# Hybrid attention and mLSTM block followed by two modulated attention-convolution layers

A Trainium2 kernel in raw Bass, and a series of changes to it. Each change is traced through the code, then its result is given.

The sync engine streams weight chunks of up to four 128-row tiles through the three-slot ring `raw`; the scalar engine writes a rounded copy to `hi`, the vector engine writes the remainder to `lo`, and the tensor engine sums the products into pairs of `mm` banks that alternate by group. The semaphores `raw_loaded`, `hi_done`, `lo_done` and `mm_done` order that ring, and `group_free0` and `group_free1` release the bank pairs. The banks `pa` and `pv` hold norm sums, scores, head outputs and modulation columns, each with a `bank..._full` and a `bank..._free` count. The four mLSTM heads share two-slot buffers such as `emA`, `sM` and `hmA`, indexed by `h % 2` and handed between the scalar and vector engines by counted semaphores. Reads after writes on one engine are mostly fenced by `settle`, which waits for the last count that the engine posted through its `Own`.

## The inputs

The reference program's inputs, by name, type and shape:

~~~text
x: float32 [1, 256, 1024]
positions: int32 [1, 256]
g_mix_pre: float32 [1, 1024]
w_in: float32 [1, 1024, 3080]
b_igate: float32 [1, 4]
b_fgate: float32 [1, 4]
g_mlstm_out: float32 [1, 512]
w_out: float32 [1, 1024, 1024]
g_mix_post: float32 [1, 1024]
g_mlp_pre: float32 [1, 1024]
w_up: float32 [1, 1024, 4096]
w_down: float32 [1, 4096, 1024]
g_mlp_post: float32 [1, 1024]
c_2: float32 [1, 1024]
positions_2: int32 [1, 256]
ada_w_2: float32 [2, 1024, 6144]
ada_b_2: float32 [2, 6144]
norm1_g_2: float32 [2, 1024]
w_in_2: float32 [2, 1024, 4608]
lambda_q1_2: float32 [2, 64]
lambda_k1_2: float32 [2, 64]
lambda_q2_2: float32 [2, 64]
lambda_k2_2: float32 [2, 64]
subln_g_2: float32 [2, 128]
w_attn_o_2: float32 [2, 512, 1024]
dw_conv_w_2: float32 [2, 31, 1, 512]
dw_conv_b_2: float32 [2, 512]
conv_ln_g_2: float32 [2, 512]
conv_ln_b_2: float32 [2, 512]
w_conv_o_2: float32 [2, 512, 1024]
w_out_2: float32 [2, 1024, 1024]
norm2_g_2: float32 [2, 1024]
w_ffn_in_2: float32 [2, 1024, 5632]
w_ffn_out_2: float32 [2, 2816, 1024]
final_g_2: float32 [1024]
~~~

## The kernel

This version passes the check below. Parts that the changes do not touch are left out, as marked.

~~~python
from contextlib import ExitStack
import numpy as np
import concourse.bass as bass
from concourse import mybir
F32 = mybir.dt.float32
F32R = mybir.dt.float32r
I32 = mybir.dt.int32
ALU = mybir.AluOpType
ACT = mybir.ActivationFunctionType
AX = mybir.AxisListType
P = 128
S = 256
TT = S // P
D = 1024
KD = D // P
GF = 512
GT = GF // P
CK = 4
RING = 3
LEAD = 2
EPS = 1e-6
EPS_SUB = 1e-5
QK = 64
SCALE = QK ** -0.5
ATTN_HEADS = 4
FAR = 3e38
FAR_EXP = 41.0
TAPS_AT_IN = (5, 8, 8, 8, 8, 0, 8, 0)
TAPS_IN_UNIT = (8, 8, 8, 8, 8, 8, 14, 14)
UNITS = 8
TAPS = 31
WARM = 4
MH = 4
F0 = 32
LAYERS = 2
MODS = 48
ADA_W = D
ADA_T = ADA_W // P
ADA_GROUPS = MODS // ADA_T
ADA_RING = 3
ADA_P = KD
LAMBDA_INIT = [0.8 - 0.6 * float(np.exp(-0.3 * l)) for l in range(LAYERS)]
MAGIC = 1.5 * 2.0 ** 23
TWO_PI = (6.28125, 0.0019350051879882812, 3.0199157663446332e-07)
PI = float(np.float32(np.pi))
BEFORE_PI = 3.1415925
C_ID, C_ROT, C_ONE = 0, P, 2 * P
C_ADD, C_UP, C_FREQ = 3 * P, 6 * P, 9 * P
C_ALL = 9 * P + 1
# ... lines 50 to 71 left out
class Tally:
    def __init__(self):
        self.n = {}
    def __call__(self, name, by=1):
        self.n[name] = self.n.get(name, 0) + by
        return self.n[name]
    def seen(self, name):
        return self.n.get(name, 0)
class Own:
    def __init__(self, eng, sem, steps):
        self.eng, self.sem, self.steps, self.n, self.last = eng, sem, steps, Tally(), None
    def __call__(self, ins, name=None, value=None):
        name = name or self.steps
        ins.then_inc(self.sem(name), 1)
        self.last = name, value or self.n(name)
        return self.last[1]
    def settle(self):
        self.eng.wait_ge(self.sem(self.last[0]), self.last[1])
def plan(t):
    chunks, groups = [], {}
    def group(name, w, cols, tiles, start=0):
        _, ids = groups.setdefault(name, (len(groups), []))
        for k in range(start, tiles, CK):
# ... lines 95 to 100 left out
            ids.append(len(chunks))
            chunks.append((nk, parts))
    w = t["w_in"][0]
    for n in range(6):
# ... lines 105 to 108 left out
    for n in range(8):
        group(("up", n), t["w_up"][0], [(n * GF, GF)], KD)
    for n in range(2):
        group(("down", n), t["w_down"][0], [(n * GF, GF)], 32)
    for l in range(LAYERS):
        w = t["w_in_2"][l]
        for n in (3, 4, 0, 1, 2, 5, 6, 7, 8):
            group((l, "in", n), w, [((n + 3) * 256, 256), ((n + 5) * 256, 256)] if n in (3, 4) else [(n * GF, GF)], KD)
        for branch, w_o in (("attn", t["w_attn_o_2"][l]), ("conv", t["w_conv_o_2"][l])):
            for n in range(2):
                group((l, branch, n), w_o, [(n * GF, GF)], GT)
        for start in (0, CK):
            for n in range(2):
                group((l, "out", n), t["w_out_2"][l], [(n * GF, GF)], start + CK, start)
        for n in range(11):
            group((l, "ffn", n), t["w_ffn_in_2"][l], [(n * 256, 256), (2816 + n * 256, 256)], KD)
        for n in range(2):
            group((l, "down", n), t["w_ffn_out_2"][l], [(n * GF, GF)], 22)
    return chunks, groups
def two_blocks(nc, t, consts, out):
    chunks, groups = plan(t)
    NCH = len(chunks)
    first = {name: ids[0] for name, (_, ids) in groups.items()}
    pieces = LAYERS * ADA_GROUPS * ADA_P
    stages = [(range(groups[("out", 0)][1][1], first[(0, "in", 3)]), 5, lambda c: 1.0 if c < first[("down", 0)] else 1.15)]
    for l, after_ffn in ((0, 6), (1, 1)):
        stages.append((range(first[(l, "ffn", 0)], first[(1, "in", 3)] if l == 0 else first[(1, "down", 0)]), after_ffn,
                       lambda c: 1.0 if c < first[(0, "down", 0)] else 0.9))
    ada_pos, ada_at = [], {}
    for window, count, share in stages:
        until = np.cumsum([share(c) for c in window[:-2]])
        for j in range(count * ADA_P):
            ada_pos.append(window[int(np.searchsorted(until, (j + 0.5) / (count * ADA_P) * until[-1]))])
            if j % ADA_P == ADA_P - 1:
                ada_at[ada_pos[-1] + 1] = divmod(len(ada_pos) // ADA_P - 1, ADA_GROUPS)
    pack, srcs = {}, [
        ("g_mix_pre", t["g_mix_pre"][0], KD), ("g_mlstm", t["g_mlstm_out"][0], MH), ("g_mix_post", t["g_mix_post"][0], KD),
        ("g_mlp_pre", t["g_mlp_pre"][0], KD), ("g_mlp_post", t["g_mlp_post"][0], KD), ("c", t["c_2"][0], KD),
        ("final", t["final_g_2"], KD)]
    for l in range(LAYERS):
        srcs += [(("norm1", l), t["norm1_g_2"][l], KD), (("norm2", l), t["norm2_g_2"][l], KD), (("subln", l), t["subln_g_2"][l], 1),
                 (("convb", l), t["dw_conv_b_2"][l], GT), (("lng", l), t["conv_ln_g_2"][l], GT), (("lnb", l), t["conv_ln_b_2"][l], GT)]
    NROW = 0
# ... lines 152 to 154 left out
    NMOD = LAYERS * MODS
    landed, count = [], [0] * RING
    for c, (nk, parts) in enumerate(chunks):
        count[c % RING] += 16 * len(parts)
        landed.append(count[c % RING])
    whole = [False] * NCH
    for name, (_, ids) in groups.items():
# ... lines 162 to 164 left out
    with ExitStack() as ctx:
        def sb(name, shape, dt=F32, on=ctx):
            return on.enter_context(nc.sbuf_tensor(name, shape, dt))
        def ps(name, shape):
            return ctx.enter_context(nc.psum_tensor(name, shape, F32))
        sems = {}
        def sem(name):
            if name not in sems:
                sems[name] = nc.alloc_semaphore(name)
            return sems[name]
        gate_rows_dram = nc.dram_tensor("gate_rows_dram", [MH, 2 * S], F32).ap()
# ... lines 176 to 257 left out
        ones = cst[:, C_ONE:C_ONE + P]
        def pcols(name):
            at, _, tiles = pack[name]
            return parT[:, at:at + tiles]
        def banks(name):
            g = groups[name][0]
            return mm[:, 2 * (g % 2):2 * (g % 2) + 2, :]
        def tile_of(src, f):
            return src[:, f // 2, (f % 2) * S:(f % 2) * S + S]
        def freed(name):
            g = groups[name][0]
            return f"group_free{g % 2}", g // 2 + 1
        ahead_of_norm = [("out", 1), ("down", 1)] + [(l, stage, 1) for l in range(LAYERS) for stage in ("out", "down")]
        todoA = [(("in", 2), 1)] + [(("in", g), j) for g in (3, 4, 5) for j in range(2)]
        def todoB(l):
            return [((l, "in", g), j) for g in (5, 6, 7, 8) for j in range(2)]
        def out_chunks(l):
            return sorted(groups[(l, "out", 0)][1] + groups[(l, "out", 1)][1])
        filled, heads_at, sums_at, squares_at = Tally(), [], [], []
        block = ctx.enter_context(nc.Block())
        @block.sync
        def _(sp):
            sp.dma_start(cst[:, 0:C_ADD], consts[:, 0:C_ADD]).then_inc(sem("squares_loaded"), 16)
            for half in range(2):
                f = slice(half * D // 2, (half + 1) * D // 2)
                for tt in range(TT):
                    sp.dma_start(xin[:, tt, f], t["x"][0, tt * P:tt * P + P, f]).then_inc(sem(f"x_loaded{half}"), 16)
            sp.dma_start(posi[0:1, 0:S], t["positions"]).then_inc(sem("pos_loaded"), 16)
            sp.dma_start(posi[0:1, S:2 * S], t["positions_2"]).then_inc(sem("pos_loaded"), 16)
            j = 0
            for c, (nk, parts) in enumerate(chunks):
                while j < pieces and ada_pos[j] + 3 == c:
                    i, k = j // ADA_P, j % ADA_P
                    if j >= ADA_RING:
                        sp.wait_ge(sem("ada_used"), j - ADA_RING + 1)
                    src = t["ada_w_2"][i // ADA_GROUPS, k * P:(k + 1) * P, i % ADA_GROUPS * ADA_W:(i % ADA_GROUPS + 1) * ADA_W]
                    sp.dma_start(ada_raw[:, j % ADA_RING, :], src).then_inc(sem(f"ada_loaded{j % ADA_RING}"), 16)
                    j += 1
                if c >= RING:
                    if whole[c - RING]:
                        sp.wait_ge(sem("mm_done"), c - RING + 1)
                    else:
                        sp.wait_ge(sem("lo_done"), int(splits[c - RING]))
                if c == 2:
                    sp.dma_start(cst[:, C_ADD:], consts[:, C_ADD:]).then_inc(sem("const_loaded"), 16)
                for at, w, src in parts:
                    sp.dma_start(raw[:, c % RING, 0:nk, at:at + w], src).then_inc(sem(f"raw_loaded{c % RING}"), 16)
            for i in range(4):
                kh, tt = i // TT, i % TT
                sp.wait_ge(sem(f"out_ready{kh}"), tt + 1)
                f = slice(kh * GF, kh * GF + GF)
                sp.dma_start(out[0, tt * P:tt * P + P, f], outt[:, tt, f]).then_inc(sem("stored"), 16)
            sp.wait_ge(sem("stored"), 64)
        @block.tensor
        def _(pe):
# ... lines 313 to 319 left out
            def full(ins, i):
                ins.then_inc(sem(f"bank{i}_full"), 1)
                filled(i)
            def wait(name, by=1):
                pe.wait_ge(sem(name), n(name, by))
# ... lines 325 to 348 left out
            def chunk(name, j, *acts, token_major=False, ready=None, per=1):
                g, ids = groups[name]
                c = ids[j]
                nk = chunks[c][0]
                begin(name, j)
                b0 = 2 * (g % 2)
                for kk in range(nk):
                    k = CK * j + kk
                    if ready == "norm_ready":
                        wait("norm_hi_ready")
                        tile_products(b0, c % RING, kk, k, range(GT), acts, False, (0, 1))
                        wait("norm_ready")
                        ins = tile_products(b0, c % RING, kk, k, range(GT), acts, j == len(ids) - 1 and kk == nk - 1, (2,))
                        continue
                    if ready and k % per == 0:
                        wait(ready)
                    ends = j == len(ids) - 1 and kk == nk - 1
                    if token_major:
                        for tt in range(TT):
                            tok = slice(tt * P, tt * P + P)
                            for i, (w, a) in enumerate(products(c % RING, acts)):
                                ins = pe.matmul(mm[:, b0 + tt, :], a[:, k, tok], w[:, kk, :], start=(k == 0 and i == 0),
                                                stop=(ends and i == 2), skip_group_check=True)
                    elif not (name in ahead_of_norm and j == len(ids) - 1):
                        ins = tile_products(b0, c % RING, kk, k, range(GT), acts, ends)
                if name in ahead_of_norm and j == len(ids) - 1:
                    for tiles, done in (((0, 1), "half_done"), ((2, 3), None)):
                        for kk in range(nk):
                            ins = tile_products(b0, c % RING, kk, CK * j + kk, tiles, acts, kk == nk - 1)
                        if done:
                            ins.then_inc(sem(done), 1)
                ins.then_inc(sem("mm_done"), 1)
                if c in ada_at:
                    l, q = ada_at[c]
                    i = l * ADA_GROUPS + q
                    pe.wait_ge(sem("ada_used"), (i + 1) * ADA_P)
                    b = bank(2)
                    for f in range(ADA_T):
                        ins = pe.matmul(b[:, f:f + 1], ada_acc[:, i % 2, f * P:(f + 1) * P], ones[:, 0:1], start=(f == 0), stop=True,
                                        skip_group_check=True)
                    full(ins, 2)
            def product(name, *acts, **kw):
                for j in range(len(groups[name][1])):
                    chunk(name, j, *acts, **kw)
            def sum_squares():
                bank("a")
                for pair in range(KD // 2):
                    wait("sq_ready")
                    for k in (2 * pair, 2 * pair + 1):
                        ins = pe.matmul(pa[:, 0:S], ones, sq[:, k, :], start=(k == 0), stop=(k == KD - 1))
                full(ins, "a")
            def sum_squares_late(last=((6,), (7,))):
# ... lines 401 to 405 left out
                for tiles in ((4, 5),) + last:
                    wait("sq_ready")
                    for k in tiles:
                        ins = pe.matmul(pa[:, 0:S], ones, sq[:, k, :], start=False, stop=(k == KD - 1))
                full(ins, "a")
            def keep_warm():
                if n.seen("bank1"):
                    pe.wait_ge(sem("bank1_free"), n.seen("bank1"))
                for _ in range(WARM):
                    pe.matmul(pv[1][:, 0:S], ident, cst[:, C_ID:C_ID + S], start=True, stop=True)
# ... lines 416 to 443 left out
            def head_squares():
                wait("hsq_ready")
                full(pe.matmul(bank("a")[:, 0:S], ones, sq[:, 0, :], start=True, stop=True), "a")
# ... lines 447 to 471 left out
            chunk(("in", 1), 0, act_hi, act_lo)
            pe.wait_ge(sem(freed(("in", 0))[0]), freed(("in", 0))[1])
            rope(qk1, "q")
            chunk(("in", 1), 1, act_hi, act_lo)
            pe.wait_ge(sem(freed(("in", 1))[0]), freed(("in", 1))[1])
            rope(qk1, "k")
            chunk(("in", 2), 0, act_hi, act_lo, token_major=True)
# ... lines 479 to 487 left out
            def m_scores(h):
                b = bank(0)
                r = slice(QK * (h % 2), QK * (h % 2) + QK)
                q, k = mqk[r, h // 2, :], mqk[r, 2 + h // 2, :]
                pe.matmul(b[:, 0:S], k[:, 0:P], q, start=True, stop=True)
                full(pe.matmul(b[:, S:3 * P], k[:, P:S], q[:, P:S], start=True, stop=True), 0)
# ... lines 494 to 503 left out
            def out_pieces(half, ks):
                name = ("out", half)
                g, ids = groups[name]
                for k in ks:
                    j, kk = divmod(k, CK)
                    if kk == 0:
                        begin(name, j)
                    if half == 0:
                        wait("act_ready")
                    ins = tile_products(2 * (g % 2), ids[j] % RING, kk, k, range(GT), ((att_hi, att_lo), (act_hi, act_lo))[j], k == KD - 1)
                    if kk == CK - 1:
                        ins.then_inc(sem("mm_done"), 1)
            for i in range(UNITS):
                if i < len(todoA):
                    name, j = todoA[i]
                    chunk(name, j, act_hi, act_lo, token_major=name in (("in", 2), ("in", 4)))
                if i + 1 < UNITS:
                    scores(qk1, i + 1)
                else:
                    out_pieces(0, (0, 1))
                    for g in (3, 4):
                        pe.wait_ge(sem(freed(("in", g))[0]), freed(("in", g))[1])
                    m_scores(0)
                turn(pA[:, i % 2, :])
                u = i - 1
                if u == 0:
                    pe.wait_ge(sem(freed(("in", 2))[0]), freed(("in", 2))[1])
                if u >= 0:
                    apply_v(ptA[:, u % 2, :], v1, u * QK, QK, QK * (u % 2), u % 2 == 1)
                if i == 3:
                    wait("gate_rows_ready")
                    b = bank(0)
                    for tt in range(TT):
                        ins = pe.transpose(b[:, 4 * tt:4 * tt + 4], gate[:, 5, tt * P:tt * P + P], ident[0:4, 0:4])
                    full(ins, 0)
            out_pieces(1, (0,))
            u = UNITS - 1
            apply_v(ptA[:, u % 2, :], v1, u * QK, QK, QK * (u % 2), True)
            out_pieces(0, (2,))
            for h, (half, ks) in enumerate(((1, (1,)), (0, (3,)), (1, (2,)), (1, (3,)))):
                m_sums(h)
                if h + 1 < MH:
                    m_scores(h + 1)
                out_pieces(half, ks)
                head_squares()
                squares_at.append(filled.seen("a"))
            out_pieces(0, (4, 5, 6, 7))
            chunk(("out", 1), 1, act_hi, act_lo)
            for late in (True, False):
                if late:
                    sum_squares_late(((6, 7),))
                else:
                    sum_squares()
                keep_warm()
            for g in range(8):
                product(("up", g), act_hi, act_lo, ready="norm_ready" if g == 0 else None)
            product(("down", 0), u_hi, u_lo, ready="u_ready", per=4)
            product(("down", 1), u_hi, u_lo)
            for late in (True, False):
                if late:
                    sum_squares_late(((6, 7),))
                else:
                    sum_squares()
                keep_warm()
            for l in range(LAYERS):
                product((l, "in", 3), act_hi, act_lo, ready="norm_ready")
                for g in (4, 0):
                    product((l, "in", g), act_hi, act_lo)
                chunk((l, "in", 1), 0, act_hi, act_lo)
                pe.wait_ge(sem(freed((l, "in", 0))[0]), freed((l, "in", 0))[1])
                rope(qk2, "q")
                chunk((l, "in", 1), 1, act_hi, act_lo)
                chunk((l, "in", 2), 0, act_hi, act_lo, token_major=True)
                pe.wait_ge(sem(freed((l, "in", 1))[0]), freed((l, "in", 1))[1])
                rope(qk2, "k")
                chunk((l, "in", 2), 1, act_hi, act_lo, token_major=True)
                wait("rope_done", 4)
                scores(qk2, 0)
# ... lines 582 to 597 left out
                for i in range(UNITS):
# ... lines 599 to 601 left out
                    if i % 2 == 0 and i >= 2:
                        if i == 2:
                            pe.wait_ge(sem(freed((l, "in", 2))[0]), freed((l, "in", 2))[1])
                        apply_v(ptB, v2, (i // 2 - 1) * P, P, 0, True)
                        heads_at.append(filled.seen(2))
# ... lines 607 to 652 left out
            for tiles in ((0, 1), (4, 5), (6,), (7,)):
                if tiles != (0, 1):
                    wait("sq_ready")
                for k in tiles:
                    for tt in range(TT):
# ... lines 658 to 662 left out
        def _(act):
            a = Own(act, sem, "act_step")
            n = Tally()
            def wait(name, by=1):
                act.wait_ge(sem(name), n(name, by))
            def full(i):
                wait(f"bank{i}_full")
                return pa if i == "a" else pv[i]
            def split(c):
                if c >= NCH or whole[c]:
                    return
                act.wait_ge(sem(f"raw_loaded{c % RING}"), landed[c])
                if c >= RING:
                    act.wait_ge(sem("mm_done"), c - RING + 1)
                nk = chunks[c][0]
                a(act.activation(hi[:, c % RING, 0:nk, :], raw[:, c % RING, 0:nk, :], ACT.Copy), "hi_done")
            def steps(name):
                for c in groups[name][1]:
                    split(c + LEAD)
            def complete(name):
                act.wait_ge(sem("mm_done"), groups[name][1][-1] + 1)
                return banks(name)
            def evacuate(name, dst, func=ACT.Copy, scale=1.0):
                a(act.activation(dst, complete(name), func, scale=scale), *freed(name))
            loaded = [None]
            def log_tables():
                if loaded[0] != "log":
                    act.preload_act_table_set("natural_log_exp_and_others")
                loaded[0] = "log"
            def exp_tables():
                if loaded[0] != "exp":
                    act.preload_act_table_set("exp_and_others")
                loaded[0] = "exp"
            def other(func):
                loaded[0] = None
                return func
            def rstd_from(width, eps, slot, n=S, i="a"):
                log_tables()
                b = full(i)
                a(act.activation(rstd[:, slot, 0:n], b[:, 0:n], ACT.Ln, scale=1.0 / width, bias=small[:, eps:eps + 1]), f"bank{i}_free")
                a.settle()
                a(act.activation(rstd[:, slot, 0:n], rstd[:, slot, 0:n], ACT.Exp, scale=-0.5), "rstd_ready")
            def squares_of_x(ready="x_ready"):
                log_tables()
                for pair in range(KD // 2):
                    wait(ready)
                    k = slice(2 * pair, 2 * pair + 2)
                    a(act.activation(sq[:, k, :], x[:, k, :], ACT.Square), "sq_ready")
            def squares_late(name):
                log_tables()
                for k in (slice(0, 2), slice(2, 4), slice(4, 6), slice(6, 7), slice(7, 8)):
                    if k.stop < KD:
                        wait("x_ready")
                    else:
                        act.wait_ge(sem(freed(name)[0]), freed(name)[1])
                    a(act.activation(sq[:, k, :], x[:, k, :], ACT.Square), "sq_ready")
            def high_of_norm(src, shift=None):
                for k in range(KD):
                    wait("hf_ready")
                    bias = shift[:, k:k + 1] if shift is not None else 0.0
                    a(act.activation(act_hi[:, k, :], src(k), ACT.Identity, bias=bias), "norm_hi_ready")
            def high(src, dst, ready, done, scale=1.0):
                wait(ready)
                a(act.activation(dst, src, ACT.Copy, scale=scale), done)
# ... lines 727 to 732 left out
            def take_turned(pt):
                a(act.activation(pt, full(1)[:, 0:3 * P], ACT.Copy), "bank1_free")
# ... lines 735 to 737 left out
            for lo_, hi_ in ((0, 16), (16, TAPS)):
                act.dma_start(cwr[lo_:hi_, :, :], t["dw_conv_w_2"][:, lo_:hi_].rearrange("l j o c -> j (l o) c")).then_inc(sem("conv_weights_loaded"), 16)
            squares_of_x("x_tiles_ready")
            split(0)
            wait("eps_ready")
            rstd_from(D, 0, 0)
            split(1)
            high_of_norm(lambda k: hng[:, k, :])
            wait("c_loaded")
            a(act.activation(ca[:, 0, :], pcols("c"), ACT.Exp, scale=-1.0), "c_exp_ready")
            wait("lam_dots_ready")
            a(act.activation(lams[0:1, 4:8], lams[0:1, 0:4], ACT.Exp), "lam_exps_ready")
            steps(("in", 0))
            evacuate(("in", 0), qk1[:, 0:4, :])
            split(groups[("in", 1)][1][0] + LEAD)
            wait("angles_ready")
            a(act.activation(tabs[:, :, :], tabs[:, :, :], other(ACT.Sin)), "tables_ready")
            split(groups[("in", 1)][1][1] + LEAD)
            evacuate(("in", 1), qk1[:, 4:8, :])
            log_tables()
            split(groups[("in", 2)][1][0] + LEAD)
            exps(0, sA, pA)
            wait("gates_biased")
            a(act.activation(gate[:, 2, :], gate[:, 1, :], ACT.Abs))
            a.settle()
            a(act.activation(gate[:, 2, :], gate[:, 2, :], ACT.Exp, scale=-1.0))
            a.settle()
            a(act.activation(gate[:, 2, :], gate[:, 2, :], ACT.Ln, bias=1.0), "softplus_ready")
            exp_tables()
            def m_exps(h):
                wait("mexp_arg_ready")
                a(act.activation(sM[:, h % 2, :], sM[:, h % 2, :], ACT.Exp))
                a(act.activation(emA[:, h % 2, :], bcA[:, h, S:2 * S], ACT.Exp, scale=2.0), "mexp_done")
            def m_sums_out(h):
                b = pv[2]
                act.wait_ge(sem("bank2_full"), sums_at[h])
                a(act.activation(sq[:, 0, :], b[:, 0:S], ACT.Square), "hsq_ready")
                a(act.activation(bcA[:, h, 0:S], b[:, S:2 * S], ACT.Square), "den_ready")
                if h >= 2:
                    act.wait_ge(sem("of_ready"), MH + h - 1)
                a(act.activation(hmA[:, h % 2, :], b[:, 0:S], ACT.Copy), "bank2_free", sums_at[h])
            def m_root(h):
                log_tables()
                wait("head_sum_ready")
                i = h % 2
                a(act.activation(rstd[:, i, :], emA[:, i, :], ACT.Ln, scale=1.0 / P))
                a.settle()
                a(act.activation(rstd[:, i, :], rstd[:, i, :], ACT.Exp, scale=-0.5), "rstd_ready")
            def m_high(h):
                high(hf[:, h % 2, :], act_hi[:, 4 + h, :], "of_ready", "act_hi_ready")
            for i in range(UNITS):
                if i < len(todoA):
                    name, j = todoA[i]
                    split(groups[name][1][j] + LEAD)
                else:
                    m_exps(0)
                    m_exps(1)
                    evacuate(("in", 5), mo[:, :, :], ACT.Tanh, 0.5)
                if i + 1 < UNITS:
# ... lines 797 to 801 left out
                if i == 2:
                    act.wait_ge(sem("gates_out"), 16)
                    for h in range(MH):
                        act.dma_start(bcA[:, h, :], gate_rows_dram[h].partition_broadcast(P)).then_inc(sem("gates_spread"), 16)
                if i < len(todoA) and j == 1:
                    if name[1] == 2:
                        evacuate(name, v1[:, :, :])
                    elif name[1] == 3:
                        evacuate(name, mqk[:, :, :])
                    elif name[1] == 4:
                        evacuate(name, mv[:, :, :])
                if i >= 2 and i % 2 == 0:
                    h = i // 2 - 1
                    high(hf[:, h % 2, :], att_hi[:, h, :], "of_ready", "act_hi_ready")
            split(groups[("out", 0)][1][0] + LEAD)
            high(hf[:, 1, :], att_hi[:, MH - 1, :], "of_ready", "act_hi_ready")
            for h in range(MH):
                m_sums_out(h)
                if h:
                    m_high(h - 1)
                m_root(h)
                if h + 2 < MH:
                    m_exps(h + 2)
                if h == 2:
                    split(groups[("out", 1)][1][0] + LEAD)
            m_high(MH - 1)
            a.n("banka_free", MH)
            n("banka_full", MH)
            def post_norm(stage):
                log_tables()
                src = complete((stage, 0))
                for b in range(2):
                    a(act.activation(sq[:, 2 * b:2 * b + 2, :], src[:, b, :].rearrange("p (a s) -> p a s", a=2), ACT.Square), "sq_ready")
                wait("half_done")
                src = banks((stage, 1))
                for b in range(2):
                    if b:
                        complete((stage, 1))
                    a(act.activation(sq[:, 4 + 2 * b:6 + 2 * b, :], src[:, b, :].rearrange("p (a s) -> p a s", a=2), ACT.Square), "sq_ready")
                rstd_from(D, 0, 0)
            for c in groups[("out", 0)][1][1:] + groups[("out", 1)][1][1:]:
                split(c + LEAD)
            post_norm("out")
            squares_of_x()
            rstd_from(D, 0, 1)
            high_of_norm(lambda k: hf[:, k % 4, :])
            for g in range(8):
                steps(("up", g))
                if g:
                    act.wait_ge(sem("u_ready"), g)
                a(act.activation(sq[:, 0:4, :], complete(("up", g)), ACT.Relu), *freed(("up", g)))
                a.settle()
                a(act.activation(sq[:, 4:8, :], sq[:, 0:4, :], ACT.Square))
                a.settle()
                a(act.activation(u_hi[:, 4 * g:4 * g + 4, :], sq[:, 4:8, :], ACT.Copy), "u_hi_ready")
            steps(("down", 0))
            steps(("down", 1))
            post_norm("down")
            for l in range(LAYERS):
                if l == 0:
                    squares_of_x()
                rstd_from(D, 0, 1)
                high_of_norm(lambda k: hf[:, k % 4, :], shift=modT[:, l * MODS:l * MODS + KD])
                exp_tables()
                for part in range(2):
                    name, k = (l, "in", 3 + part), slice(2 * part, 2 * part + 2)
                    steps(name)
                    src = complete(name)
                    a(act.activation(cu[:, k, TAPS - 1:], src[:, 0, :].rearrange("p (a s) -> p a s", a=2), ACT.Copy))
                    a(act.activation(csq[:, k, :], src[:, 1, :].rearrange("p (a s) -> p a s", a=2), ACT.Tanh, scale=0.5), *freed(name))
                for g in (0, 1):
                    steps((l, "in", g))
                    evacuate((l, "in", g), qk2[:, 4 * g:4 * g + 4, :])
                steps((l, "in", 2))
                evacuate((l, "in", 2), v2[:, :, :])
                def head_of(h):
                    b = pv[2]
                    act.wait_ge(sem("bank2_full"), heads_at[l * ATTN_HEADS + h])
                    a(act.activation(sq[:, 0, :], b[:, 0:S], ACT.Square), "hsq_ready")
                    a(act.activation(on[:, h, :], b[:, 0:S], ACT.Copy), "bank2_free", heads_at[l * ATTN_HEADS + h])
                def head_sum(h):
                    a(act.activation(hs[:, h, :], full("a")[:, 0:S], ACT.Copy), "banka_free")
                def heads_rstd(h, src, name):
                    a.settle()
# ... lines 886 to 941 left out
        def _(pool):
            p = Own(pool, sem, "pool_step")
            for r, ap, tiles in list(pack.values())[1::2]:
                pool.dma_start(rows[r:r + tiles, :], ap.rearrange("(r p) -> r p", p=P)).then_inc(sem("more_params_loaded"), 16)
            pairs = lamr[:].rearrange("o (l c) i d -> o l c i d", c=2)
            for i, name in enumerate(("lambda_q1_2", "lambda_k1_2", "lambda_q2_2", "lambda_k2_2")):
                for l in range(LAYERS):
                    pool.dma_start(pairs[0:1, l, i // 2, i % 2, :], t[name][l:l + 1, :]).then_inc(sem("lam_loaded"), 16)
            p(pool.memset(wg[:, :, :], 0.0))
            p.settle()
            for r, col, bias in ((0, 3072, "b_igate"), (F0, 3072 + MH, "b_fgate")):
                pool.dma_start(wg[:, :, r:r + MH], t["w_in"][0, :, col:col + MH].rearrange("(k p) f -> p k f", p=P)).then_inc(sem("gate_weights_loaded"), 16)
                pool.dma_start(gbias[r:r + MH, :], t[bias].rearrange("o h -> h o")).then_inc(sem("gate_weights_loaded"), 16)
        @block.vector
        def _(dve):
            v = Own(dve, sem, "dve_step")
            n = Tally()
            def wait(name, by=1):
                dve.wait_ge(sem(name), n(name, by))
            def full(i):
                wait(f"bank{i}_full")
                return pv[i]
            def link(ins, name=None, value=None):
                v(ins, name, value)
                v.settle()
            def split(c):
                if c >= NCH or whole[c]:
                    return
                dve.wait_ge(sem("hi_done"), int(splits[c]))
                nk = chunks[c][0]
                v(dve.tensor_tensor(lo[:, c % RING, 0:nk, :], raw[:, c % RING, 0:nk, :], hi[:, c % RING, 0:nk, :].bitcast(F32),
                                    ALU.subtract), "lo_done")
# ... lines 974 to 989 left out
            def advance(c):
                split(c + LEAD)
                ada_columns(c - 1)
                for j in range(pieces):
                    if ada_pos[j] == c:
                        ada_piece(j)
            def steps(name):
                for c in groups[name][1]:
                    advance(c)
            def complete(name):
                dve.wait_ge(sem("mm_done"), groups[name][1][-1] + 1)
                return banks(name)
            def low(src, d_hi, d_lo, hi_done, done, scale=None, shift=None):
                wait(hi_done)
                h = d_hi.bitcast(F32)
# ... lines 1005 to 1010 left out
                v(ins, done)
            def normalise(gain, slot, dst, shift=None):
                wait("rstd_ready")
                def low_part(k):
                    low(dst(k), act_hi[:, k, :], act_lo[:, k, :], "norm_hi_ready", "norm_ready",
                        shift=shift[:, k:k + 1] if shift is not None else None)
# ... lines 1017 to 1026 left out
            def conv_work(l):
                for j, k in [(j, 2 * part + a) for part in range(2) for j in range(TAPS) for a in range(2)]:
# ... lines 1029 to 1033 left out
                    else:
                        dve.wait_ge(sem(f"conv_step{k}"), v.n.seen(f"conv_step{k}"))
                        v(dve.scalar_tensor_tensor(out=cacc[:, k, :], in0=src, scalar=w, in1=cacc[:, k, :], op0=ALU.mult, op1=ALU.add), name)
                    yield
# ... lines 1038 to 1069 left out
            for j in range(4):
# ... lines 1071 to 1074 left out
                dve.sem_inc(sem("x_tiles_ready"), 1)
            wait("sq_ready", 2)
            v(dve.tensor_tensor(sq[:, 0:2, :], sq[:, 0:2, :], sq[:, 2:4, :], ALU.add), "sq_added")
            n("sq_ready", 2)
# ... lines 1079 to 1090 left out
            link(dve.tensor_tensor(ca[:, 1, :], ca[:, 0, :], pcols("c"), ALU.mult), "c_ready")
            wait("lam_loaded", 16 * 4 * LAYERS)
            link(dve.tensor_tensor(lamp[0:1, :, :], lamr[0:1, :, 0, :], lamr[0:1, :, 1, :], ALU.mult))
            v(dve.tensor_reduce(lams[0:1, 0:4], lamp[0:1, :, :], AX.X, ALU.add), "lam_dots_ready")
# ... lines 1095 to 1132 left out
            def low_of_heads(h):
                low(hf[:, h % 2, :], att_hi[:, h, :], att_lo[:, h, :], "act_hi_ready", "act_ready")
                v.settle()
            softmax_max(0, sA)
            b = full(2)
            wait("gate_weights_loaded", 64)
            v(dve.tensor_scalar(gate[:, 0, :], b[0:MH, 0:S], gbias[0:MH, :], None, ALU.add))
            v(dve.tensor_scalar(gate[:, 1, :], b[F0:F0 + MH, 0:S], gbias[F0:F0 + MH, :], None, ALU.add), "bank2_free")
            v.settle()
            dve.sem_inc(sem("gates_biased"), 1)
            link(dve.memset(gate[:, 7, :], 0.0))
            def m_args(h):
                i = h % 2
                b = bcA[:, h, :]
                dve.wait_ge(sem("gates_spread"), 16 * MH)
                v(dve.scalar_tensor_tensor(out=sM[:, i, 0:S], in0=b[:, 0:S], scalar=acol[:, 0, h:h + 1], in1=cst[:, C_UP:C_UP + S],
                                           op0=ALU.add, op1=ALU.add))
                v(dve.scalar_tensor_tensor(out=sM[:, i, S:3 * P], in0=b[:, P:S], scalar=acol[:, 1, h:h + 1], in1=cst[:, C_UP + S:C_UP + 3 * P],
                                           op0=ALU.add, op1=ALU.add), "mexp_arg_ready")
            def m_weights(h):
                i = h % 2
                wait("mexp_done")
                link(dve.scalar_tensor_tensor(out=pM[:, i, :], in0=full(0)[:, 0:3 * P], scalar=SCALE, in1=sM[:, i, :],
                                              op0=ALU.mult, op1=ALU.mult), "bank0_free")
                dve.sem_inc(sem("mweights_ready"), 1)
            def m_larger(h):
                i = h % 2
                wait("den_ready")
                link(dve.tensor_tensor(emA[:, i, :], emA[:, i, :], bcA[:, h, 0:S], ALU.max))
            def m_total(h):
                i = h % 2
                dve.wait_ge(sem("banka_full"), squares_at[h])
                link(dve.scalar_tensor_tensor(out=emA[:, i, :], in0=emA[:, i, :], scalar=EPS * P, in1=pa[:, 0:S], op0=ALU.mult, op1=ALU.add), "banka_free", squares_at[h])
                dve.sem_inc(sem("head_sum_ready"), 1)
            def m_final(h):
                i = h % 2
                wait("rstd_ready")
                link(dve.scalar_tensor_tensor(out=hf[:, 2 + i, :], in0=hmA[:, i, :], scalar=cols[:, 32 + h:33 + h], in1=rstd[:, i, :],
                                              op0=ALU.mult, op1=ALU.mult))
                if h == 0:
                    dve.wait_ge(sem(freed(("in", 5))[0]), freed(("in", 5))[1])
                v(dve.scalar_tensor_tensor(out=hf[:, i, :], in0=mo[:, h, :], scalar=1.0, in1=hf[:, 2 + i, :], op0=ALU.add, op1=ALU.mult), "of_ready", MH + h + 1)
            def m_low(h):
                low(hf[:, h % 2, :], act_hi[:, 4 + h, :], act_lo[:, 4 + h, :], "act_hi_ready", "act_ready")
                v.settle()
            def take_heads(h):
                v(dve.tensor_copy(hf[:, h % 2, :], full(2)[:, 0:S]), "bank2_free")
                v.settle()
                dve.sem_inc(sem("of_ready"), 1)
            for i in range(UNITS):
                probs(i, pA)
# ... lines 1184 to 1220 left out
            def add_squares(rest):
                wait("sq_ready", 2)
                v(dve.tensor_tensor(sq[:, 0:2, :], sq[:, 0:2, :], sq[:, 2:4, :], ALU.add), "sq_added")
                n("sq_ready", rest)
            def post_norm(stage, gain):
                add_squares(2)
                wait("rstd_ready")
                n("half_done")
                n("sq_ready", 4)
                for pair in range(KD // 2):
                    name = (stage, pair // 2)
                    src = complete(name)
                    for a in range(2):
                        k = 2 * pair + a
                        f = k % GT
                        ins = dve.scalar_tensor_tensor(out=hf[:, f, :], in0=tile_of(src, f), scalar=gain[:, k:k + 1], in1=rstd[:, 0, :],
                                                       op0=ALU.mult, op1=ALU.mult)
                        v(ins, *(freed(name) if f == GT - 1 else ()))
                    v.settle()
                    k, f = slice(2 * pair, 2 * pair + 2), slice(2 * (pair % 2), 2 * (pair % 2) + 2)
                    link(dve.tensor_tensor(x[:, k, :], x[:, k, :], hf[:, f, :], ALU.add), "x_ready")
# ... lines 1242 to 1252 left out
            post_norm("down", pcols("g_mlp_post"))
            def update(name, half, gain):
                src = banks(name)
                for f in range(GT):
# ... lines 1257 to 1285 left out
                def taps(count):
                    for _ in range(count):
                        next(conv, None)
# ... lines 1289 to 1310 left out
                def heads_normed(h):
                    wait("heads_ready")
                    v(dve.scalar_tensor_tensor(out=on[:, h, :], in0=on[:, h, :], scalar=cols[:, 36 + l:37 + l], in1=hs[:, h, :],
                                               op0=ALU.mult, op1=ALU.mult), "o_ready")
# ... lines 1315 to 1383 left out
_INS = ["x", "positions", "g_mix_pre", "w_in", "b_igate", "b_fgate", "g_mlstm_out", "w_out", "g_mix_post", "g_mlp_pre",
# ... lines 1385 to 1388 left out
def kernel(**inputs):
# ... lines 1390 to 1395 left out
    for name in _INS:
        a = _np.ascontiguousarray(inputs[name])
        arrays[f"in_{name}_dram"] = a
        aps[name] = nc.dram_tensor(f"in_{name}_dram", a.shape, _mybir.dt.from_np(a.dtype), kind="ExternalInput").ap()
    c = constants()
    arrays["constants_dram"] = c
    consts = nc.dram_tensor("constants_dram", c.shape, _mybir.dt.float32, kind="ExternalInput").ap()
    out = nc.dram_tensor("out_0_dram", (1, S, D), _mybir.dt.float32, kind="ExternalOutput").ap()
# ... lines 1404 to 1407 left out
~~~

## The check

Each version is built for the chip and then run in the instruction-level simulator with its race detector on. The run must end, and the outputs must be finite and agree with the reference within bounds. A version can fail by a data race (a PSUM bank conflict among them), a semaphore race, a deadlock, NaN or inf, wrong values, a read of memory that it has not written, or a refusal by the build. The simulator fills memory that was never written with NaN and refuses most reads of bytes that still belong to an earlier tile.

## Change 1, to the kernel above

~~~diff
--- before.py
+++ after.py
@@ -767,6 +767,8 @@
             def m_exps(h):
                 wait("mexp_arg_ready")
                 a(act.activation(sM[:, h % 2, :], sM[:, h % 2, :], ACT.Exp))
+                if h >= 2:
+                    act.wait_ge(sem("head_sum_ready"), h - 1)
                 a(act.activation(emA[:, h % 2, :], bcA[:, h, S:2 * S], ACT.Exp, scale=2.0), "mexp_done")
             def m_sums_out(h):
                 b = pv[2]
@@ -817,11 +819,11 @@
             high(hf[:, 1, :], att_hi[:, MH - 1, :], "of_ready", "act_hi_ready")
             for h in range(MH):
                 m_sums_out(h)
+                if h + 2 < MH:
+                    m_exps(h + 2)
                 if h:
                     m_high(h - 1)
                 m_root(h)
-                if h + 2 < MH:
-                    m_exps(h + 2)
                 if h == 2:
                     split(groups[("out", 1)][1][0] + LEAD)
             m_high(MH - 1)
~~~

On the scalar engine the change calls m_exps(h + 2) directly after m_sums_out(h), ahead of m_high(h - 1) and m_root(h), and makes its write of emA wait on head_sum_ready for heads 2 and 3. Two things are to be checked: whether emA[:, h % 2, :] still holds head h's sum when m_root(h) reads it, and whether mexp_arg_ready and head_sum_ready are posted without needing later scalar-engine work.

In the pass h = 0 the scalar queue now holds `m_sums_out(0)`, `m_exps(2)`, `m_root(0)`. `m_exps(2)` waits for `head_sum_ready` at 2 - 1 = 1, which `m_total(0)` posts once its sum is in `emA[:, 0, :]`. It then writes `emA[:, h % 2, :]`, slot 0 again, from head 2's part of `bcA`. `m_root(0)` waits for the same count of 1, already met, and its Ln reads `emA[:, 0, :]`.

The Exp that wrote the slot posts `mexp_done`, which the scalar engine does not await before the Ln, and the only `a.settle()` in `m_root` follows the Ln. The Trainium skill's page "ScalarE: Activation LUTs" has back-to-back ACTIVATEs overlapping by about 93 ns. The read is unordered behind the write, and head 0's sum is overwritten.

`m_args` itself waits only for `gates_spread`. `m_larger(0)` needs `den_ready`, and `head_squares` needs `hsq_ready`; `m_sums_out(0)` posts both ahead of the moved call. The printed waits behind these posts need no later scalar work, so the queue reaches the unordered read of `emA`.

Verdict: it fails with a data race.

Result: the version failed with a data race.

~~~text
RaceCondition: Single-core race (core 0)
READ(emA) without proper synchronization with prior op WRITE(emA) which is Activation instruction #96, but this READ is only synchronized with Activation instructions through #93.
Prior Instruction I-9429 : ACT Activation wait:S[head_sum_ready]>=1 out=[dt.float32@emA_set:[[512, 128], [1, 256]]] in=[dt.float32@bcA_set+1280:[[2048, 128], [1, 256]], 0, 2, 0] func=ActivationFunctionType.Exp  update:S[mexp_done]++1
Current Instruction I-9432 : ACT Activation wait:S[head_sum_ready]>=1 out=[dt.float32@rstd_set:[[512, 128], [1, 256]]] in=[dt.float32@emA_set:[[512, 128], [1, 256]], 0, 0.0078125, 0] func=ActivationFunctionType.Ln  update:S[act_step]++1
~~~

## Change 2, to the kernel above

~~~diff
--- before.py
+++ after.py
@@ -130,7 +130,7 @@
     NCH = len(chunks)
     first = {name: ids[0] for name, (_, ids) in groups.items()}
     pieces = LAYERS * ADA_GROUPS * ADA_P
-    stages = [(range(groups[("out", 0)][1][1], first[(0, "in", 3)]), 5, lambda c: 1.0 if c < first[("down", 0)] else 1.15)]
+    stages = [(range(groups[("out", 0)][1][1], first[(0, "in", 3)]), 5, lambda c: 0.85 if c < first[("down", 0)] else 1.3)]
     for l, after_ffn in ((0, 6), (1, 1)):
         stages.append((range(first[(l, "ffn", 0)], first[(1, "in", 3)] if l == 0 else first[(1, "down", 0)]), after_ffn,
                        lambda c: 1.0 if c < first[(0, "down", 0)] else 0.9))
@@ -274,6 +274,7 @@
         def out_chunks(l):
             return sorted(groups[(l, "out", 0)][1] + groups[(l, "out", 1)][1])
         filled, heads_at, sums_at, squares_at = Tally(), [], [], []
+        last_product = (LAYERS - 1, "down", 1)
         block = ctx.enter_context(nc.Block())
         @block.sync
         def _(sp):
~~~

The change reweights the first entry of stages, from 1.0 and 1.15 to 0.85 and 1.3, which moves ada_pos and ada_at, and adds an unread name, last_product. Two things are to be checked: whether every chunk in ada_at passes through chunk() with bank 2 filled in the order ada_columns takes it, and whether the ada_raw loads and their waits on ada_used form no cycle with the chunk ring.

A key of `ada_at` is `ada_pos[-1] + 1`. The first window opens with chunk 1 of `("out", 0)`, handled by `out_pieces` without a look at `ada_at`; chunk 1 of `("out", 1)`, 16 up and 16 down chunks follow, all through `chunk()`. `window[:-2]` leaves 32 shares, 18 × 0.85 + 14 × 1.3 = 33.5. Pieces 7, 15, 23, 31 and 39 fall at indices 7, 15, 21, 26 and 31 of the window, so the keys are the chunks at indices 8, 16, 22, 27 and 32: five distinct chunks inside `chunk()`. `advance(c)` calls `ada_columns(c - 1)`, the last at index 33, so both engines take bank 2 in ascending order.

Ahead of chunk c = `ada_pos[j] + 3` the sync engine waits for `ada_used` at j - 2, which is piece j - 3. Positions never decrease, so that piece stands at chunk c - 3 or earlier, and `advance` there splits at most chunk c - 1, whose load is already issued. The tensor engine posts `mm_done` before its wait on `ada_used`. Every wait points backwards, and no cycle forms.

Verdict: it passes the check.

Result: the version passed the check.

## Change 3, to the kernel above

~~~diff
--- before.py
+++ after.py
@@ -827,11 +827,14 @@
             m_high(MH - 1)
             a.n("banka_free", MH)
             n("banka_full", MH)
-            def post_norm(stage):
+            def first_squares(stage, gain):
                 log_tables()
                 src = complete((stage, 0))
                 for b in range(2):
                     a(act.activation(sq[:, 2 * b:2 * b + 2, :], src[:, b, :].rearrange("p (a s) -> p a s", a=2), ACT.Square), "sq_ready")
+                for f in range(GT):
+                    a(act.activation(hf[:, f, :], tile_of(src, f), ACT.Copy, scale=gain[:, f:f + 1]), *(freed((stage, 0)) if f == GT - 1 else ()))
+            def post_norm(stage):
                 wait("half_done")
                 src = banks((stage, 1))
                 for b in range(2):
@@ -839,18 +842,18 @@
                         complete((stage, 1))
                     a(act.activation(sq[:, 4 + 2 * b:6 + 2 * b, :], src[:, b, :].rearrange("p (a s) -> p a s", a=2), ACT.Square), "sq_ready")
                 rstd_from(D, 0, 0)
-            for c in groups[("out", 0)][1][1:] + groups[("out", 1)][1][1:]:
-                split(c + LEAD)
+            split(groups[("out", 0)][1][1] + LEAD)
+            first_squares("out", pcols("g_mix_post"))
+            split(groups[("out", 1)][1][1] + LEAD)
             post_norm("out")
-            squares_of_x()
-            rstd_from(D, 0, 1)
-            high_of_norm(lambda k: hf[:, k % 4, :])
-            for g in range(8):
-                steps(("up", g))
-                if g:
-                    act.wait_ge(sem("u_ready"), g)
-                a(act.activation(sq[:, 0:4, :], complete(("up", g)), ACT.Relu), *freed(("up", g)))
-                a.settle()
+            for pair in range(KD // 2):
+                wait("x_ready")
+                for k in (2 * pair, 2 * pair + 1):
+                    a(act.activation(act_hi[:, k, :], x[:, k, :], ACT.Copy, scale=pcols("g_mlp_pre")[:, k:k + 1]), "norm_hi_ready")
+                k = slice(2 * pair, 2 * pair + 2)
+                a(act.activation(sq[:, k, :], x[:, k, :], ACT.Square), "sq_ready")
+            def square_up(g):
+                wait("relu_ready")
                 a(act.activation(sq[:, 4:8, :], sq[:, 0:4, :], ACT.Square))
                 a.settle()
                 a(act.activation(u_hi[:, 4 * g:4 * g + 4, :], sq[:, 4:8, :], ACT.Copy), "u_hi_ready")
~~~

On the scalar engine the change splits post_norm into first_squares and a remainder, scales tiles into hf and act_hi there, and replaces the loop over the up groups with a function square_up. Two things are to be checked: whether freed((stage, 0)) and hf stay ordered against the vector engine's post_norm, and whether hi_done, u_hi_ready and freed(("up", g)) are still posted for every up group.

`evacuate` on the scalar engine brings `group_free0` to 1, 2 and 3 for `("in", 0)`, `("in", 2)` and `("in", 4)`. Count 4 belongs to `("out", 0)`: the vector engine's `post_norm` posts it with its write of tile k = 3, and `v.settle()` awaits that count before the `tensor_tensor` adds `hf[:, f, :]` to `x`. Now `first_squares` posts `freed((stage, 0))` as well, at f = 3, ahead of the `rstd_ready` that the vector engine awaits. That signal orders the scalar writes of `hf`.

At pair 1 `group_free0` therefore already stands at 4, and the settle waits for neither `hf[:, 2, :]` nor `hf[:, 3, :]`. The Trainium skill's page "VectorE: DVE Perf Modes" states that the DRAIN does not make a same-engine read after write safe, so the add races with the writes of `hf`.

The loop `for g in range(8):` is gone with its `steps(("up", g))` and Relu, and no printed line calls `square_up`. Those missing posts stall the up groups, whose first product needs all eight `norm_hi_ready`, posted here only after `x_ready`. The race comes first.

Verdict: it fails with a data race.

Result: the version failed with a data race.

~~~text
RaceCondition: Single-core race (core 0)
READ(hf) without proper synchronization with prior op WRITE(hf) which is DVE instruction #200, but this READ is only synchronized with DVE instructions through #199.
Prior Instruction I-10811 : DVE TensorScalarPtr wait:S[mm_done]>=15 out=[dt.float32@hf_set+512:[[1024, 128], [1, 256]]] in=[dt.float32@mm_set+512:[[2048, 128], [1, 256]], dt.float32@parT_set+14:[[110, 128], [1, 1]], dt.float32@rstd_set:[[512, 128], [1, 256]]] op0=AluOpType.mult reverse0=False op1=AluOpType.mult reverse1=False apply_transpose=False is_tensor_scalar_addr=False is_scalar_tensor_tensor=True is_tensor_tensor_scan=False negate_second_output=False  update:S[dve_step]++1
[cut]
~~~

## Change 4, to the kernel above

~~~diff
--- before.py
+++ after.py
@@ -273,7 +273,7 @@
             return [((l, "in", g), j) for g in (5, 6, 7, 8) for j in range(2)]
         def out_chunks(l):
             return sorted(groups[(l, "out", 0)][1] + groups[(l, "out", 1)][1])
-        filled, heads_at, sums_at, squares_at = Tally(), [], [], []
+        filled, heads_at, sums_at = Tally(), [], []
         block = ctx.enter_context(nc.Block())
         @block.sync
         def _(sp):
@@ -546,7 +546,6 @@
                     m_scores(h + 1)
                 out_pieces(half, ks)
                 head_squares()
-                squares_at.append(filled.seen("a"))
             out_pieces(0, (4, 5, 6, 7))
             chunk(("out", 1), 1, act_hi, act_lo)
             for late in (True, False):
@@ -767,6 +766,8 @@
             def m_exps(h):
                 wait("mexp_arg_ready")
                 a(act.activation(sM[:, h % 2, :], sM[:, h % 2, :], ACT.Exp))
+                if h >= 2:
+                    act.wait_ge(sem("head_sum_ready"), h - 1)
                 a(act.activation(emA[:, h % 2, :], bcA[:, h, S:2 * S], ACT.Exp, scale=2.0), "mexp_done")
             def m_sums_out(h):
                 b = pv[2]
@@ -817,11 +818,11 @@
             high(hf[:, 1, :], att_hi[:, MH - 1, :], "of_ready", "act_hi_ready")
             for h in range(MH):
                 m_sums_out(h)
+                if h + 2 < MH:
+                    m_exps(h + 2)
                 if h:
                     m_high(h - 1)
                 m_root(h)
-                if h + 2 < MH:
-                    m_exps(h + 2)
                 if h == 2:
                     split(groups[("out", 1)][1][0] + LEAD)
             m_high(MH - 1)
@@ -1161,8 +1162,8 @@
                 link(dve.tensor_tensor(emA[:, i, :], emA[:, i, :], bcA[:, h, 0:S], ALU.max))
             def m_total(h):
                 i = h % 2
-                dve.wait_ge(sem("banka_full"), squares_at[h])
-                link(dve.scalar_tensor_tensor(out=emA[:, i, :], in0=emA[:, i, :], scalar=EPS * P, in1=pa[:, 0:S], op0=ALU.mult, op1=ALU.add), "banka_free", squares_at[h])
+                wait("banka_full")
+                link(dve.scalar_tensor_tensor(out=emA[:, i, :], in0=emA[:, i, :], scalar=EPS * P, in1=pa[:, 0:S], op0=ALU.mult, op1=ALU.add), "banka_free")
                 dve.sem_inc(sem("head_sum_ready"), 1)
             def m_final(h):
                 i = h % 2
~~~

The change moves m_exps(h + 2) ahead of m_high(h - 1) and m_root(h) with a wait on head_sum_ready, and replaces squares_at in m_total with running counts of banka_full and banka_free. Two things are to be checked: whether m_total's counts name head h's own fill and release of pa, and whether emA[:, h % 2, :] holds head h's sum when m_root(h) reads it.

`rstd_from(D, 0, 0)` on the scalar engine takes fill 1 of `pa` for the first norm and posts `banka_free` 1. Head 0's `head_squares()` is fill 2, the number that `squares_at[0]` held. `wait("banka_full")` counts the vector engine's own waits, and `m_total(0)` makes the first, so it asks for 1, met long before. `m_sums_out(0)` posts `hsq_ready` for the tensor engine and then `den_ready` for `m_larger(0)`. The matmul into `pa[:, 0:S]` and the vector read of `pa[:, 0:S]` share one bank with nothing between them. The Trainium skill's page "PSUM — Partial Sum Buffer" lists this pairing as a collision that returns wrong data. The settle inside `link` awaits `banka_free` 1, also already met.

At h = 0 `m_exps(2)` overwrites `emA[:, 0, :]`, and `m_root(0)` reads it with no `a.settle()` between, a second fault. That write and that read both wait for `head_sum_ready` at 1, which `m_total(0)` posts behind its read of `pa`, so the bank conflict is met first.

Verdict: it fails with a data race.

Result: the version failed with a data race.

~~~text
PsumBankConflict: PSUM bank conflict (core 0): DVE READ(pa) and the earlier PE WRITE(pa) both use PSUM bank 4, partitions 0-31, and nothing orders them: the earlier instruction is PE instruction #657 and engine DVE is only synchronized with PE instructions through #644. Two engines may not access one 2048-byte PSUM bank within the same 32-partition quadrant at the same time, reads included and whether or not their bytes overlap (here partitions 0-127 on PE and 0-127 on DVE): the bank is one single-ported RAM per partition and the hardware does not arbitrate. On trn2 the NEFF runs to completion and NRT reports TRAINIUM_NC_ERROR_TYPE_PSUM_COLLISION (NRT_EXEC_COMPLETED_WITH_ERR, code 1004), a colliding read can return corrupted data and a colliding Activation or DVE write is mostly dropped; measured for every pairing of a PE write, an Activation read or write and a DVE read or write in one block, clean across quadrants and across banks. Order the two with a semaphore wait, or put them on different banks. (neuron-cc's scheduler fences such pairs, in a pass concourse does not run; Tile serializes the accesses to each PSUM bank.)
[cut]
~~~
